# A change to a kernel

A Trainium2 kernel in Tile. Each change is traced through the code before it is run; then its result is given, and at the end why.

## The inputs

From the reference program:

~~~python
D_MODEL = 1024
BATCH = 1
SEQ = 1024
DEPTH = 1
GRID_W = 64
CTX_LEN = 256
D_MIX = D_MODEL
RET_DIM = 64
RET_WIDTH = D_MIX // 2
RET_HEADS = RET_WIDTH // RET_DIM
RWKV_DIM = 64
RWKV_WIDTH = D_MIX - RET_WIDTH
RWKV_HEADS = RWKV_WIDTH // RWKV_DIM
DECAY_LORA = 64
ICLR_LORA = 64
GATE_LORA = 128
CHUNK = 128
CONV_W = 3
N_EXPERTS = 16
EC_CAPACITY = 2
D_EXPERT = D_MODEL
ROPE_BASE = 10000.0
NORM_EPS = 1e-6
RWKV_GN_EPS = 64e-5
RET_COLS = 5 * RET_WIDTH
RWKV_SPLITS = (RWKV_WIDTH, RWKV_WIDTH, RWKV_WIDTH, DECAY_LORA, DECAY_LORA, ICLR_LORA, GATE_LORA, GATE_LORA)
RWKV_COLS = sum(RWKV_SPLITS)
D_IN = RET_COLS + RWKV_COLS
CHUNK_2 = 64
Q_BLOCK = 128
MAX_STREAM_OFFSET = 65536
LRU_WIDTH = D_MODEL
LRU_BLOCKS = 8
CONV_WIDTH = 4
LRU_C = 8.0
ATTN_HEADS = 8
ATTN_HEAD_DIM = D_MODEL // (2 * ATTN_HEADS)
ATTN_V_DIM = 2 * ATTN_HEAD_DIM
ATTN_QK_WIDTH = ATTN_HEADS * 2 * ATTN_HEAD_DIM
ATTN_WIDTH = ATTN_HEADS * ATTN_V_DIM
ROPE_THETA = 500000.0
MEM_TOKENS = 256
TOP_K = 2
def setup_inputs(seed=0):
    out = dict(first_inputs(seed))
    for name, value in second_inputs(seed + 1).items():
        if name != "x":
            out[name + "_2"] = value
    return out
def setup_inputs(seed=0):
    import zlib
    import numpy as np
    out = dict(_drawn_inputs(seed))
    spreads = {}
    factors = {'lru_ba_2': 24.692,
     'lru_bx_2': 8.0,
     'q_norm_2': 3.174,
     'k_norm_2': 3.111,
     'lambda_q1_2': 8.0,
     'lambda_k1_2': 8.0,
     'subln_2': 3.581,
     'norm_cx_2': 6.627,
     'norm_mem_2': 5.928,
     'cq_norm_2': 8.0,
     'ck_norm_2': 8.0,
     'b_group_2': 30.192,
     'b_router_2': 37.12,
     'lambda_q2_2': 8.0,
     'lambda_k2_2': 8.0,
     'norm_ffn_2': 8.0}
    for name, (base, spread) in spreads.items():
        noise = np.random.default_rng([zlib.crc32(name.encode()), seed]).standard_normal(out[name].shape)
        drawn = base * np.exp(spread * noise) if base else spread * noise
        out[name] = __import__('jax').numpy.asarray(drawn.astype(out[name].dtype))
    for name, factor in factors.items():
        out[name] = (out[name] * factor).astype(out[name].dtype)
    return out
~~~

## The kernel

This version passes the check below. Parts that the changes do not touch are left out, as marked.

~~~python
import math
from contextlib import ExitStack
import numpy as np
import concourse.bass as bass
import concourse.tile as tile
from concourse import mybir
from concourse._compat import with_exitstack
F32 = mybir.dt.float32
F32R = mybir.dt.float32r
BF16 = mybir.dt.bfloat16
I32 = mybir.dt.int32
U32 = mybir.dt.uint32
# ... lines 13 to 15 left out
PSUM = bass.MemoryType.PSUM
DRAM = bass.MemoryType.DRAM
P = 128
D = 1024
# ... lines 20 to 48 left out
class Weights:
    def __init__(self, E, pool, name, width, kper, raw_bufs, hl_bufs, raw_pool=None):
        self.E, self.pool, self.name = E, pool, name
# ... lines 52 to 55 left out
    def piece(self, src, ncols, k0, nk):
        E, nc = self.E, self.E.nc
# ... lines 58 to 60 left out
        raw = self.raw_pool.tile([P, w], F32, tag=f"{self.name}_raw", bufs=self.raw_bufs, name=f"{self.name}_raw{i}")
        hi = self.pool.tile([P, w], F32R, tag=f"{self.name}_hi", bufs=self.hl_bufs, name=f"{self.name}_hi{i}")
        lo = self.pool.tile([P, w], F32R, tag=f"{self.name}_lo", bufs=self.hl_bufs, name=f"{self.name}_lo{i}")
# ... lines 64 to 75 left out
    def full(self, src, ncols, nk=KD, kper=None):
        out = []
        kper = kper or self.kper
        for k0 in range(0, nk, kper):
            hi, lo = self.piece(src, ncols, k0, min(kper, nk - k0))
# ... lines 81 to 92 left out
    nc.gpsimd.tensor_tensor(r, t, E.mhalf.to_broadcast([P, n]), op=OP.pow)
    return r
def row_norm(E, pool, x, name, sq_bufs=None):
# ... lines 96 to 103 left out
    E.const = ctx.enter_context(tc.tile_pool(name="const", bufs=1))
    E.misc = ctx.enter_context(tc.tile_pool(name="misc", bufs=2))
    E.dram = ctx.enter_context(tc.tile_pool(name="dscratch", bufs=1, space=DRAM))
    E.ident = E.const.tile([P, P], F32, name="ident")
    nc.sync.dma_start(E.ident, consts["ident"])
    E.mhalf = E.const.tile([P, 1], F32, name="mhalf")
    nc.vector.memset(E.mhalf, -0.5)
    E.ones_row = E.const.tile([1, P], F32, name="ones_row")
    nc.vector.memset(E.ones_row, 1.0)
    E.ones_col = E.const.tile([P, 1], F32, name="ones_col")
    nc.vector.memset(E.ones_col, 1.0)
def phase_mod(E, A):
    nc, tc = E.nc, E.tc
    E.mod = E.const.tile([P, KD, 2], F32, name="modcols")
    E.s1 = E.const.tile([P, KD, 2], F32, name="s1")
    E.cs = E.const.tile([P, 2, KD], F32, name="cs")
    c2 = load_cols(E, "c2", [A.b_mod[0, 0:2 * D].rearrange("(r p) -> r p", p=P),
                             A.norm_gains[0, 0].rearrange("(r p) -> r p", p=P)])
    with tc.tile_pool(name="modp", bufs=1) as pool, tc.tile_pool(name="modps", bufs=1, space=PSUM) as pp:
# ... lines 123 to 139 left out
        tp = E.ps_small.tile([P, 512], F32, tag="sm", name="modtp")
# ... lines 141 to 149 left out
    E.bcd = E.dram.tile([4, D], F32, name="bcd")
# ... lines 151 to 182 left out
def phase_h(E, A):
    nc, tc = E.nc, E.tc
    E.hTh = E.hpool.tile([P, KD, TA], F32R, name="hTh")
    E.hTl = E.hpool.tile([P, KD, TA], F32R, name="hTl")
    with tc.tile_pool(name="php", bufs=3, side="right") as pool, tc.tile_pool(name="phps", bufs=3, space=PSUM, side="right") as pp:
        for g0, gn in ((0, 4), (4, 4), (8, 2)):
# ... lines 189 to 196 left out
            for k in range(KD):
                ps = pp.tile([P, 512], F32, tag="tp", name=f"htp{g0}_{k}")
# ... lines 199 to 208 left out
                hi, lo = (a[:, k, g0 * P:g0 * P + n] for a in (E.hTh, E.hTl))
# ... lines 210 to 214 left out
def phase_in(E, A):
# ... lines 216 to 230 left out
    E.FA = [[dt(f"FA{p}{d}", [P, NC, 2, C]) for d in range(2)] for p in range(NPAIR)]
    E.FB = [[dt(f"FB{p}{d}", [P, NC, 2, C]) for d in range(2)] for p in range(NPAIR)]
    E.VC = [dt(f"VC{p}", [TA, P]) for p in range(NPAIR)]
    E.BV = [dt(f"BV{p}", [P, T]) for p in range(NPAIR)]
    E.Ld = [dt(f"Ld{g}", [64, C, C]) for g in range(5)]
    E.SGd = [dt(f"SGd{d}", [P, T]) for d in range(2)]
    Ud = [dt(f"Ud{m}", [P, TA + 4]) for m in range(16)]
    E.RD = {n: dt(f"RD{n}", [TA if n in "kv" else T, 512]) for n in "qkvfb"}
    E.PT = E.rwk.tile([P, NPAIR, 2, NC], F32, name="PT")
    with ExitStack() as st:
        wp = st.enter_context(tc.tile_pool(name="inW", bufs=1))
        ep = st.enter_context(tc.tile_pool(name="inE", bufs=3))
        up = st.enter_context(tc.tile_pool(name="inU", bufs=1))
        tp = st.enter_context(tc.tile_pool(name="inT", bufs=1))
        rp = st.enter_context(tc.tile_pool(name="inR", bufs=1))
        pp = st.enter_context(tc.tile_pool(name="inP", bufs=4, space=PSUM))
# ... lines 247 to 318 left out
        def prep(p, bi):
# ... lines 320 to 324 left out
            tl = lambda tag, bufs=1: tp.tile([P, 512], F32, tag=tag, bufs=bufs, name=f"{tag}_{nm}")
# ... lines 326 to 430 left out
        def tri(g):
            B = 32
# ... lines 433 to 446 left out
            lo, hi = slice(0, B), slice(B, C)
# ... lines 448 to 521 left out
def phase_chain(E, A):
    nc, tc = E.nc, E.tc
    G = 4
    E.Yd = E.dram.tile([P, NPAIR, 2, 16, C], F32, name="Yd")
    with ExitStack() as st:
        ld = st.enter_context(tc.tile_pool(name="chL", bufs=2))
        wk = st.enter_context(tc.tile_pool(name="chW", bufs=2))
# ... lines 529 to 549 left out
        for p in range(NPAIR):
            S = wk.tile([P, 2, 2, C], F32, tag="ST", bufs=3, name=f"S0_{p}")
            nc.gpsimd.memset(S, 0.0)
            for g in range(5):
# ... lines 554 to 557 left out
                for d in range(2):
# ... lines 559 to 623 left out
                    r1, r2 = (0, 32) if d == 0 else (32, 0)
                    for c in range(G):
                        for h in range(2):
                            b = 64 * h
                            N = UT[:, c, h, 128 * h:128 * h + 64]
                            nc.tensor.matmul(px[b + r2:b + r2 + 32, c, 0:32], N[b + r1:b + r1 + 32, r2:r2 + 32],
                                             TD[b + r1:b + r1 + 32, c, r2:r2 + 32], start=True, stop=True)
                    X = wk.tile([P, G, 32], F32, tag="Xm", name=f"X_{nm}")
                    for h in range(2):
                        b = 64 * h + r2
                        nc.vector.tensor_copy(X[b:b + 32], px[b:b + 32, :, 0:32])
                    for c in range(G):
                        for h in range(2):
                            b = 64 * h
                            nc.tensor.matmul(px[b + r1:b + r1 + 32, c, 64:96], X[b + r2:b + r2 + 32, c, :],
                                             TD[b + r2:b + r2 + 32, c, r2:r2 + 32], start=True, stop=True)
                    for h in range(2):
                        b = 64 * h + r1
                        nc.vector.tensor_copy(TD[b:b + 32, :, r2:r2 + 32], px[b:b + 32, :, 64:96])
# ... lines 643 to 670 left out
                for i in range(G):
                    pc = ps_ch.tile([P, 2, 2, C], F32, tag="ch", name=f"pc{g}{p}{i}")
                    for d in range(2):
                        c = i if d == 0 else G - 1 - i
                        if not lat:
                            for h in range(2):
                                hs = slice(64 * h, 64 * h + 64)
                                nc.tensor.matmul(pc[hs, d, h, :], GQs[d][hs, c, hs], S[hs, d, h, :], start=True, stop=False)
# ... lines 679 to 682 left out
                        nc.tensor.matmul(pc[:, d].rearrange("p h v -> p (h v)"), GQs[d][:, c, :],
                                         S[:, d].rearrange("p h v -> p (h v)"), start=True, stop=False)
# ... lines 685 to 688 left out
                    S = wk.tile([P, 2, 2, C], F32, tag="ST", bufs=3, name=f"S{g}{p}{i}")
                    if lat:
                        for d, ci in ((0, cf + i), (1, cb + G - 1 - i)):
                            nc.vector.tensor_mul(S[:, d], pc[:, d], PT4[:, p, ci, d, :].unsqueeze(2).to_broadcast([P, 2, C]))
                    else:
                        nc.gpsimd.memset(S, 0.0)
                        for d, ci in ((0, cf + i), (1, cb + G - 1 - i)):
                            for h in range(2):
                                hs = slice(64 * h, 64 * h + 64)
                                nc.vector.tensor_scalar(S[hs, d, h], pc[hs, d, h], E.PT[hs, p, d, ci:ci + 1], None, op0=OP.mult)
# ... lines 699 to 709 left out
    tp = E.rst.enter_context(tc.tile_pool(name="reT", bufs=2, side="right"))
# ... lines 711 to 726 left out
def phase_retention(E, A, tabs, others):
    nc, tc = E.nc, E.tc
    E.LatD = E.dram.tile([T, 512], F32, name="LatD")
    kp, tp, pr_, rope, dmask, qdec, vdec, cdec, qTs, kvs = tabs
# ... lines 731 to 738 left out
    for hh in range(2):
        c0 = hh * 256
        cols = slice(c0, c0 + 256)
        kty = kp.tile([P, 8 * 8 * C], F32, tag="kty", name=f"kt{hh}")
        kt = kty[:, :10 * 4 * C].rearrange("p (t h d) -> p t h d", t=10, h=4)
        kT = kp.tile([P, 8, 2, P], F32, tag="kT", name=f"kT{hh}")
        vt = kp.tile([P, 10, 4, C], F32, tag="vt", name=f"vt{hh}")
        nc.gpsimd.dma_start(kt.rearrange("p t h d -> p t (h d)"), E.RD["k"][:, cols].rearrange("(t p) f -> p t f", p=P))
        nc.gpsimd.dma_start(vt.rearrange("p t h d -> p t (h d)"), E.RD["v"][:, cols].rearrange("(t p) f -> p t f", p=P))
        for t in range(0, 8, 2):
            do_rope(kt[:, t:t + 2], t, 2, f"k{hh}_{t}")
            pk = bank(f"kTp{hh}_{t}")
# ... lines 751 to 755 left out
        KV = kp.tile([P, 2, 10, 2, C], F32, tag="KV", name=f"KV{hh}")
        for t in (8, 0, 2, 4, 6):
            vfb = tp.tile([P, 2, 4, 2, C], F32, tag="vfb", bufs=1, name=f"vfb{hh}_{t}")
            for d in range(2):
                nc.gpsimd.tensor_mul(vfb[:, :, :, d, :], vt[:, t:t + 2],
                                     vdec[:, 4 * hh:4 * hh + 4, d].unsqueeze(1).unsqueeze(3).to_broadcast([P, 2, 4, C]))
            pk = bank(f"KVp{hh}_{t}")
# ... lines 763 to 769 left out
        for d, order in ((0, (8, 9, 0, 1, 2, 3, 4, 5, 6)), (1, (9, 8, 7, 6, 5, 4, 3, 2, 1))):
            for j in range(2):
                for t0, t1 in zip(order, order[1:]):
                    nc.vector.scalar_tensor_tensor(KV[:, j, t1, d, :], KV[:, j, t0, d, :],
                                                   cdec[:, 2 * hh + j:2 * hh + j + 1], KV[:, j, t1, d, :],
                                                   op0=OP.mult, op1=OP.add)
        yt = kp.tile([P, 8 * 8 * C], F32, tag="kty", name=f"Y{hh}")
        Y = yt.rearrange("p (t h d v) -> p t h d v", t=8, h=4, d=2)
        for t in range(8):
            q = tp.tile([P, 1, 4, C], F32, tag="q", name=f"q{hh}_{t}s")
            nc.gpsimd.dma_start(q.rearrange("p o h d -> p (o h d)"), E.RD["q"][t * P:(t + 1) * P, cols])
            do_rope(q, t, 1, f"q{hh}_{t}")
            pk = bank(f"qTp{hh}_{t}")
# ... lines 783 to 785 left out
            qd = tp.tile([P, 2, 2, P], F32, tag="qd", name=f"qd{hh}_{t}")
# ... lines 787 to 793 left out
            for d in range(2):
                nc.vector.tensor_mul(qd[:, d], pkv, qdec[:, 2 * hh:2 * hh + 2, d])
            psc = bank(f"rs{hh}_{t}")
# ... lines 797 to 800 left out
            pm = tp.tile([P, 2, 2, 2, P], F32, tag="pm", bufs=1, name=f"pm{hh}_{t}")
            for j in range(2):
                for h in range(2):
                    nc.vector.tensor_mul(pm[:, j, h], sv[:, j, h].unsqueeze(1).to_broadcast([P, 2, P]),
                                         dmask[:, 4 * hh + 2 * j + h])
            yb = bank(f"y_{hh}_{t}")
# ... lines 807 to 813 left out
            sq = tp.tile([P, 8, C], F32, tag="ysq", bufs=1, name=f"ysq{hh}_{t}")
            yv = Y[:, t].rearrange("p h d v -> p (h d) v")
            nc.scalar.activation(sq, yv, AF.Square)
            ss = tp.tile([P, 8], F32, tag="yss", name=f"yss{hh}_{t}")
            nc.vector.tensor_reduce(ss, sq, axis=AX.X, op=OP.add)
            r = rstd_col(E, tp, ss, 8, 1.0 / C, 1e-6, f"yr{hh}_{t}")
            nc.vector.tensor_mul(yv, yv, r.unsqueeze(2).to_broadcast([P, 8, C]))
            g = tp.tile([P, 2, 4, C], F32, tag="gs", name=f"gs{hh}_{t}")
# ... lines 822 to 828 left out
            if t % 2:
                others.pop(0)()
def phase_out(E, A):
    nc, tc = E.nc, E.tc
    with ExitStack() as st:
        pt = st.enter_context(tc.tile_pool(name="ouP", bufs=2, space=PSUM))
        cst = st.enter_context(tc.tile_pool(name="gnC", bufs=1, side="right"))
        tp = st.enter_context(tc.tile_pool(name="gnT", bufs=2, side="right"))
        pg = st.enter_context(tc.tile_pool(name="gnP", bufs=2, space=PSUM))
        lp = st.enter_context(tc.tile_pool(name="ouL", bufs=2, side="right"))
        wp = st.enter_context(tc.tile_pool(name="ouW", bufs=1))
        py = st.enter_context(tc.tile_pool(name="gnY", bufs=1, space=PSUM))
        to = st.enter_context(tc.tile_pool(name="ouT", bufs=2))
        po = st.enter_context(tc.tile_pool(name="ouO", bufs=2, space=PSUM))
        rp = st.enter_context(tc.tile_pool(name="ouG", bufs=1))
# ... lines 844 to 856 left out
        lps = pt.tile([P, 4, P], F32, tag="tr", name="lnps")
# ... lines 858 to 860 left out
        def gates(blk):
# ... lines 862 to 864 left out
            for i in range(2):
# ... lines 866 to 868 left out
                ps = pt.tile([P, 4, P], F32, tag="tr", name=f"ltp{t}")
# ... lines 870 to 924 left out
        for k in range(KD):
            raw = wp.tile([P, D], F32, tag="raw", bufs=3, name=f"woraw{k}")
            hi = wp.tile([P, D], F32R, name=f"wohi{k}")
            lo = wp.tile([P, D], F32R, name=f"wolo{k}")
            if k < 4:
                nc.sync.dma_start(raw, wo[k * P:(k + 1) * P])
            else:
                h, q = k % 2, (k - 4) // 2 * 2
                for a in range(2):
                    nc.sync.dma_start(raw[64 * a:64 * a + 64], rw[q + a, h])
            nc.scalar.copy(hi, raw)
            nc.gpsimd.tensor_sub(lo, raw, hi)
            wts.append((hi, lo))
        g1 = bc_row(E, rp, 0, "g1row")
        s2r = bc_row(E, rp, 1, "s2row")
        sh2 = bc_row(E, rp, 2, "sh2row")
        wr = rp.tile([P, KD, 16], F32, name="wrouter")
        nc.sync.dma_start(wr, A.w_router[0].rearrange("(k p) e -> p k e", p=P))
        lg = rp.tile([P, 8, 16], F32, name="routlg")
        lp32 = rp.tile([P, 8, 32], F32, name="routp")
        nc.vector.memset(lp32, 0.0)
        def route(t, h2):
            hT = to.tile([P, KD, P], F32, tag="hT", bufs=1, name=f"h2T{t}")
            for q in range(2):
                ps = pt.tile([P, 4, P], F32, tag="tr", name=f"h2p{t}{q}")
# ... lines 950 to 952 left out
            pl = pt.tile([P, 16], F32, tag="tr", name=f"rl{t}")
# ... lines 954 to 957 left out
        for blk in range(4):
            if blk < 3:
                lT.append(gates(blk + 1))
            lTh, lTl = lT[blk]
            for t in (2 * blk, 2 * blk + 1):
# ... lines 963 to 982 left out
                pend.append((t, h2))
                if t:
                    route(*pend.pop(0))
        route(*pend.pop(0))
# ... lines 987 to 998 left out
def phase_topk(E, tp, pp):
# ... lines 1000 to 1025 left out
    ps = pp.tile([P, 2, 16], F32, name="tkps")
# ... lines 1027 to 1030 left out
def transpose_split(E, pt, x, hi, lo, name, nk=KD):
    nc = E.nc
    for q in range(0, nk, 4):
        ps = pt.tile([P, 4, P], F32, tag="tr", name=f"{name}p{q}")
        for j in range(4):
            nc.tensor.transpose(ps[:, j], x[:, (q + j) * P:(q + j + 1) * P], E.ident)
        split_hl(E, ps, hi[:, q:q + 4], lo[:, q:q + 4])
def phase_moe1(E, A):
    nc, tc = E.nc, E.tc
    with ExitStack() as st:
        wp = st.enter_context(tc.tile_pool(name="m1W", bufs=1, side="right"))
        xp = st.enter_context(tc.tile_pool(name="m1X", bufs=2, side="right"))
        tp = st.enter_context(tc.tile_pool(name="m1T", bufs=2))
        pt = st.enter_context(tc.tile_pool(name="m1P", bufs=2, space=PSUM))
# ... lines 1045 to 1047 left out
        def piece(src):
            i = cnt[0]
            cnt[0] += 1
            raw = wp.tile([P, 2, D], F32, tag="raw", bufs=10, name=f"m1r{i}")
            hi = wp.tile([P, 2, D], F32R, tag="hi", bufs=3, name=f"m1h{i}")
            lo = wp.tile([P, 2, D], F32R, tag="lo", bufs=3, name=f"m1l{i}")
            nc.sync.dma_start(raw, src.rearrange("(k p) f -> p k f", p=P))
            nc.scalar.copy(hi, raw)
            (nc.gpsimd if i < 3 else nc.vector).tensor_sub(lo, raw, hi)
            return hi, lo
        def gather(e):
            xg = xp.tile([P, D], F32, tag="xg", bufs=3, name=f"xg{e}")
            nc.gpsimd.indirect_dma_start(out=xg, out_offset=None, in_=E.h2d,
                                         in_offset=bass.IndirectOffsetOnAxis(ap=E.idx[:, e:e + 1], axis=0))
            return xg
        def down(e, hT):
            ps = [pd.tile([P, 512], F32, tag=f"d{n}", name=f"dn{e}_{n}") for n in range(2)]
            for k2 in range(4):
                hi, lo = piece(A.w_down[0, e, k2 * 256:(k2 + 1) * 256])
                for j in range(2):
                    k = 2 * k2 + j
                    for n in range(2):
                        ns = slice(n * 512, (n + 1) * 512)
                        mm3(nc, ps[n], hT[0][:, k], hT[1][:, k], hi[:, j, ns], lo[:, j, ns], k == 0, k == KD - 1)
# ... lines 1072 to 1076 left out
        def xT(e, xg):
            hi = xp.tile([P, KD, P], F32R, tag="xh", name=f"xh{e}")
            lo = xp.tile([P, KD, P], F32R, tag="xl", name=f"xl{e}")
            transpose_split(E, pt, xg, hi, lo, f"xT{e}")
            return hi, lo
        pend = None
        xgs = [gather(0), gather(1)]
        cur = xT(0, xgs[0])
        for e in range(16):
            if e + 2 < 16:
                xgs.append(gather(e + 2))
# ... lines 1088 to 1097 left out
            hh = tp.tile([P, D], F32, tag="hh", name=f"hh{e}")
            for n in range(2):
                ns = slice(n * 512, (n + 1) * 512)
                nc.scalar.activation(hh[:, ns], ps[0][n], AF.Silu)
                nc.vector.tensor_mul(hh[:, ns], hh[:, ns], ps[1][n])
            if pend is not None:
                down(*pend)
            if e + 1 < 16:
                cur = xT(e + 1, xgs[e + 1])
            hi = tp.tile([P, KD, P], F32R, tag="hTh", name=f"hTh{e}")
            lo = tp.tile([P, KD, P], F32R, tag="hTl", name=f"hTl{e}")
            transpose_split(E, pt, hh, hi, lo, f"hT{e}")
            pend = (e, (hi, lo))
        down(*pend)
def phase_res2(E, A):
    nc, tc = E.nc, E.tc
    with ExitStack() as st:
        tp = st.enter_context(tc.tile_pool(name="r2T", bufs=3))
        cp = st.enter_context(tc.tile_pool(name="r2C", bufs=1))
        xp = st.enter_context(tc.tile_pool(name="r2X", bufs=3))
        pp = st.enter_context(tc.tile_pool(name="r2P", bufs=2, space=PSUM, side="right"))
# ... lines 1119 to 1136 left out
        for t in range(8):
            if t < 7:
                rows[t + 1] = residual(t + 1)
            xs.append(normed(t, rows.pop(t)))
            if t % 2:
                norm_T(E, tp, pp, xs[t - 1:], t - 1, E.hTh, E.hTl, E.c3[:, 0:8], f"r2_{t}", nc.gpsimd)
def norm_T(E, tp, pp, xs, t0, hTh, hTl, gcol, name, low=None):
    nc = E.nc
    n = len(xs) * P
    for k in range(KD):
        ps = pp.tile([P, 512], F32, tag="tp", name=f"{name}p{k}")
# ... lines 1148 to 1154 left out
        hi = hTh[:, k, t0 * P:t0 * P + n]
        nc.scalar.copy(hi, f[:, :n])
        (low or nc.vector).tensor_sub(hTl[:, k, t0 * P:t0 * P + n], f[:, :n], hi)
def col_proj(E, pp, wts, hTh, hTl, t0, n, name, nk=KD, tag="proj"):
    ps = pp.tile([P, 512], F32, tag=tag, name=name)
    for k in range(nk):
        mm3(E.nc, ps[:, :n], wts[k][0], wts[k][1], hTh[:, k, t0:t0 + n], hTl[:, k, t0:t0 + n], k == 0, k == nk - 1)
# ... lines 1162 to 1181 left out
    E.cl = pool.tile([P, 8], F32, name="cl")
    E.ncl = pool.tile([P, 8], F32, name="ncl")
    nc.vector.tensor_scalar(E.cl, acc, -8.0, None, op0=OP.mult)
    nc.vector.tensor_scalar(E.ncl, acc, 8.0, None, op0=OP.mult)
def phase_lru(E, A):
# ... lines 1187 to 1189 left out
    with ExitStack() as st:
        wp = st.enter_context(tc.tile_pool(name="luW", bufs=1, side="right"))
        gp = st.enter_context(tc.tile_pool(name="luG", bufs=1))
        s2 = ExitStack()
        tp = s2.enter_context(tc.tile_pool(name="luT", bufs=1, side="right"))
        pp = st.enter_context(tc.tile_pool(name="luP", bufs=4, space=PSUM))
        pq = st.enter_context(tc.tile_pool(name="luQ", bufs=2, space=PSUM))
        W = Weights(E, wp, "luW", P, 8, 2, 2)
# ... lines 1198 to 1203 left out
        for m in range(KD):
# ... lines 1205 to 1208 left out
            for h in range(2):
                ps = col_proj(E, pp, wts, E.hTh, E.hTl, h * 512, 512, f"lup{m}{h}")
# ... lines 1211 to 1235 left out
            for h in range(2):
                hs = slice(h * 512, (h + 1) * 512)
                ps = col_proj(E, pp, wts, E.hTh, E.hTl, h * 512, 512, f"lgp{m}{h}")
# ... lines 1239 to 1243 left out
        tp = st.enter_context(tc.tile_pool(name="luS", bufs=1, side="right"))
        for m in range(KD):
            wts = W.full(w_in[:, 5 * D + m * P:5 * D + (m + 1) * P], P)
            s = tp.tile([P, T], F32, tag="s", bufs=2, name=f"sg{m}")
            for h in range(2):
                ps = col_proj(E, pp, wts, E.hTh, E.hTl, h * 512, 512, f"sgp{m}{h}")
                nc.scalar.activation(s[:, h * 512:(h + 1) * 512], ps, AF.Sigmoid)
            wts = W.full(A.w_lru_o_2[0, :, m * P:(m + 1) * P], P)
            for h in range(2):
                hs = slice(h * 512, (h + 1) * 512)
                ps = col_proj(E, pp, wts, gh, gl, h * 512, 512, f"ylp{m}{h}")
                nc.vector.tensor_mul(s[:, hs], s[:, hs], ps)
            nc.gpsimd.dma_start(E.mixd[m * P:(m + 1) * P], s)
def rope_setup(E, A):
    nc, tc = E.nc, E.tc
    E.ct = E.const.tile([P, 8, 8], F32, name="ropec")
    E.st = E.const.tile([P, 8, 8], F32, name="ropes")
    with tc.tile_pool(name="rs", bufs=1) as tp:
# ... lines 1262 to 1270 left out
        M = 12582912.0
# ... lines 1272 to 1287 left out
def phase_attn(E, A):
    nc, tc = E.nc, E.tc
    w_in = A.w_in_2[0]
    with ExitStack() as st:
        tp = st.enter_context(tc.tile_pool(name="atT", bufs=2))
        vp = st.enter_context(tc.tile_pool(name="atV", bufs=2))
        wp = st.enter_context(tc.tile_pool(name="atW", bufs=1))
        kp = st.enter_context(tc.tile_pool(name="atK", bufs=2))
        cp = st.enter_context(tc.tile_pool(name="atC", bufs=1))
        pp = st.enter_context(tc.tile_pool(name="atP", bufs=2, space=PSUM, side="right"))
        pt = st.enter_context(tc.tile_pool(name="atR", bufs=2, space=PSUM))
        pa = st.enter_context(tc.tile_pool(name="atS", bufs=4, space=PSUM))
        W = Weights(E, wp, "atW", 256, 2, 2, 6)
        LO, HI = slice(0, 64), slice(64, 128)
        def qk_unit(wts, u, dst, nm):
            qh, ql, ks = dst
            ps = pp.tile([P, 512], F32, tag="pj", name=f"ap{nm}")
# ... lines 1305 to 1327 left out
            def finish():
                pr = pt.tile([P, 4, P], F32, tag="tr", name=f"atr{nm}")
# ... lines 1330 to 1342 left out
        def v_unit(wts, u, v, nm):
            ps = pp.tile([P, 512], F32, tag="pj", name=f"ap{nm}")
# ... lines 1345 to 1369 left out
        def gate_units():
            hold = {}
            def unit(m, h):
                if h == 0:
                    hold[m] = W.full(w_in[:, 6 * D + m * P:6 * D + (m + 1) * P], P)
                ps = col_proj(E, pp, hold[m], E.hTh, E.hTl, h * 512, 512, f"gap{m}{h}", tag="pj")
# ... lines 1376 to 1380 left out
        def run(unit):
            f = unit()
            while pend:
                pend.pop(0)()
            if f is not None:
                pend.append(f)
        def flush():
            while pend:
                pend.pop(0)()
        state = {}
        def scores(hp, j, b):
# ... lines 1392 to 1397 left out
            nk = (b + 1) * P
            pr = tp.tile([P, 2, T], F32, tag="prob", name=f"pr{nm}")
            half = nk if nk <= 512 else 512 if nk >= 768 else nk - 256
            qs = slice(b * P, (b + 1) * P)
            for i, (n0, n1) in enumerate([(0, nk)] if nk == half else [(0, half), (half, nk)]):
# ... lines 1403 to 1408 left out
                for m in range(2):
                    if n1 == nk:
# ... lines 1411 to 1414 left out
        def weights(hp, j, b, pr):
            s = state[2 * hp + j, "st"][:, b]
            nk = (b + 1) * P
            if nk > 512:
                nc.vector.tensor_tensor(s[:, 0:2], s[:, 0:2], s[:, 4:6], op=OP.min)
            for m in range(2):
                nc.scalar.activation(pr[:, m, :nk], pr[:, m, :nk], AF.Exp, scale=-1.0, bias=s[:, m:m + 1],
# ... lines 1422 to 1424 left out
            nc.vector.scalar_tensor_tensor(pr[:, 0, :nk], pr[:, 1, :nk], s[:, 5:6], pr[:, 0, :nk], op0=OP.mult, op1=OP.add)
        def turned(hp, j, b, pr):
            nm = f"{2 * hp + j}_{b}"
            wT = tp.tile([P, 8, P], F32, tag="wT", name=f"wT{nm}")
            for k0 in range(0, b + 1, 4):
                k1 = min(b + 1, k0 + 4)
                px = pt.tile([P, 4, P], F32, tag="tr", name=f"pwT{nm}{k0}")
# ... lines 1432 to 1435 left out
        def back(hp, j, b, wT):
# ... lines 1437 to 1442 left out
            o = pt.tile([P, 4, P], F32, tag="tr", name=f"po{nm}")
# ... lines 1444 to 1448 left out
        def head_end(h):
# ... lines 1450 to 1455 left out
            def finish():
                oT = tp.tile([P, 8, P], F32, tag="wT", name=f"oT{h}")
                for q in range(2):
                    px = pt.tile([P, 4, P], F32, tag="tr", name=f"poT{h}{q}")
# ... lines 1460 to 1480 left out
        for i, (a, s) in enumerate(((A.q_norm_2, 0.125), (A.k_norm_2, 1.0))):
# ... lines 1482 to 1484 left out
            for j, (cs, lo) in enumerate(((E.ct, 0), (E.st, 8), (E.ct, 8), (E.st, 0))):
                for m in range(2):
                    nc.vector.scalar_tensor_tensor(tab[:, j, :, 2 * i + m], cs, s,
                                                   gt[:, i, lo:lo + 8].unsqueeze(1).to_broadcast([P, 8, 8]),
# ... lines 1489 to 1492 left out
        pg = pt.tile([P, 4, P], F32, tag="tr", name="gainps")
# ... lines 1494 to 1504 left out
        for n, (hp, j, b) in enumerate(steps):
# ... lines 1506 to 1530 left out
            if ends and b == 1:
                ends.pop(0)()
            if b == 7:
                ends.append(head_end(2 * hp + j))
        for f in last + ends:
            f()
def phase_mix2(E, A):
# ... lines 1538 to 1543 left out
    with ExitStack() as st:
        pp = st.enter_context(tc.tile_pool(name="mxP", bufs=3, space=PSUM))
        with ExitStack() as s2:
            op = s2.enter_context(tc.tile_pool(name="mxO", bufs=1, side="right"))
            otp = s2.enter_context(tc.tile_pool(name="mxI", bufs=3, side="right"))
            wp = s2.enter_context(tc.tile_pool(name="mxW", bufs=1, side="right"))
            tp = s2.enter_context(tc.tile_pool(name="mxT", bufs=2, side="right"))
            W = Weights(E, wp, "mxW", P, 8, 2, 2)
# ... lines 1552 to 1559 left out
            for m in range(KD):
# ... lines 1561 to 1567 left out
                for h in range(2):
                    hs = slice(h * 512, (h + 1) * 512)
                    ps = col_proj(E, pp, wts, oh, ol, h * 512, 512, f"yap{m}{h}")
# ... lines 1571 to 1573 left out
        wp = E.h3s.enter_context(tc.tile_pool(name="mwW", bufs=1, side="right"))
        E.crC = E.h3s.enter_context(tc.tile_pool(name="crC", bufs=1))
        qp = E.h3s.enter_context(tc.tile_pool(name="crQ", bufs=2))
        tp = st.enter_context(tc.tile_pool(name="mwT", bufs=2, side="right"))
        xp = st.enter_context(tc.tile_pool(name="mxX", bufs=1, side="right"))
        pt = st.enter_context(tc.tile_pool(name="mwP", bufs=2, space=PSUM))
        E.W3 = W = Weights(E, wp, "mwW", 512, 2, 2, 8, rawp)
        xs = [None] * 8
        E.hTh, E.hTl = mh, ml
        turn = lambda a, b: norm_T(E, tp, pt, xs[a:b], a, mh, ml, E.c3[:, 72:80], f"cx{a}")
# ... lines 1584 to 1595 left out
        E.cross_q = project, pj
        wout = [W.full(A.w_out_2[0, :, n * 512:(n + 1) * 512], 512) for n in range(2)]
        for n in range(2):
# ... lines 1599 to 1601 left out
            for t in range(8):
# ... lines 1603 to 1606 left out
                ps = pp.tile([P, 512], F32, tag="proj", name=f"wo2{n}{t}")
# ... lines 1608 to 1617 left out
        E.qs = {0: project(0), 1: project(1)}
# ... lines 1619 to 1629 left out
def phase_mem(E, A):
    nc, tc = E.nc, E.tc
    with ExitStack() as st:
        tp = st.enter_context(tc.tile_pool(name="meT", bufs=1))
        wp = st.enter_context(tc.tile_pool(name="meW", bufs=1))
        pp = st.enter_context(tc.tile_pool(name="meP", bufs=3, space=PSUM))
# ... lines 1636 to 1639 left out
        for t in range(2):
# ... lines 1641 to 1649 left out
            xs.append(x)
        for k in range(KD):
            ps = pp.tile([P, 512], F32, tag="tp", name=f"memT{k}")
# ... lines 1653 to 1656 left out
        for n in range(2):
            w = wp.tile([P, KD, 512], F32, tag="w", bufs=2, name=f"mew{n}")
# ... lines 1659 to 1661 left out
            for t in range(2):
                ps = pp.tile([P, 512], F32, tag="tp", name=f"mkv{n}{t}")
# ... lines 1664 to 1670 left out
                keys.append(kn)
        for t, kn in enumerate(keys):
# ... lines 1673 to 1681 left out
            pr = pp.tile([P, 512], F32, tag="tp", name=f"mkT{t}")
# ... lines 1683 to 1685 left out
def phase_cross(E, A):
    nc, tc = E.nc, E.tc
    with ExitStack() as st:
        cp = E.crC
        tp = st.enter_context(tc.tile_pool(name="crT", bufs=2))
        pt = st.enter_context(tc.tile_pool(name="crR", bufs=2, space=PSUM))
        ps_ = st.enter_context(tc.tile_pool(name="crS", bufs=3, space=PSUM))
        pl_ = st.enter_context(tc.tile_pool(name="crL", bufs=1, space=PSUM))
        project, pp = E.cross_q
        E.r2 = Route2(E, E.r2p, pl_)
# ... lines 1696 to 1705 left out
        def scores(t, q):
            pr = pt.tile([P, 4, P], F32, tag="tr", name=f"cqT{t}")
# ... lines 1708 to 1712 left out
            for g in range(2):
# ... lines 1714 to 1724 left out
                ws.append(p_)
            return ws
        def values(t, ws):
            pT = tp.tile([P, 4, 2, P], F32, tag="pT", bufs=1, name=f"cpT{t}")
            for g in range(2):
                pr = pt.tile([P, 4, P], F32, tag="tr", name=f"cpTp{t}{g}")
# ... lines 1731 to 1742 left out
        def output(t, oh, ol):
            x = tp.tile([P, D], F32, tag="x", bufs=2, name=f"x4_{t}")
            nc.sync.dma_start(x, E.x3d[sl(t)])
            for n in range(2):
                ns = slice(n * 512, (n + 1) * 512)
                ps = pp.tile([P, 512], F32, tag="pj", name=f"co{t}{n}")
# ... lines 1749 to 1756 left out
        def route(t, x):
            hT = tp.tile([P, KD, P], F32, tag="hT", bufs=1, name=f"h3T{t}")
            for q in range(2):
                pr = pt.tile([P, 4, P], F32, tag="tr", name=f"h3p{t}{q}")
# ... lines 1761 to 1768 left out
            stages.append(E.r2.logits(t, lg))
# ... lines 1770 to 1774 left out
        for t in range(11):
            if 0 < t < 7:
                qs[t + 1] = project(t + 1)
            if 0 < t < 9:
                os_[t - 1] = values(t - 1, ws.pop(t - 1))
            advance()
            if t < 8:
                ws[t] = scores(t, qs.pop(t))
            advance()
            if 1 < t < 10:
                xs[t - 2] = output(t - 2, *os_.pop(t - 2))
            advance()
            if t > 2:
                route(t - 3, xs.pop(t - 3))
        while stages:
            advance()
        E.r2.first()
NE2 = 32
NXB = 15
class Route2:
    def __init__(self, E, tp, pp):
        nc = E.nc
        t_ = lambda shape, n, dt=F32: tp.tile(shape, dt, name=n)
        self.E, self.tp, self.pp = E, tp, pp
        self.iota = t_([P, P], "iota")
        nc.gpsimd.dma_start(self.iota, E.consts["iota"])
        self.tok = t_([P, 9], "tokid")
        nc.gpsimd.dma_start(self.tok, E.consts["tokid"])
        self.tri, self.ones = t_([P, P], "tri", BF16), t_([P, P], "ones", BF16)
        nc.gpsimd.dma_start(self.tri, E.consts["tri"])
        nc.gpsimd.memset(self.ones, 1.0)
        self.eid, self.pj, self.wgt = t_([P, 8, 2], "eid"), t_([P, 8, 2], "pj"), t_([P, 8, 2], "wgt")
        self.cm = t_([P, 9, 32], "cm", BF16)
        nc.gpsimd.memset(self.cm[:, 0], 0.0)
        self.slot, self.swt = t_([P, 32], "slots"), t_([P, 32], "slotw")
        nc.gpsimd.memset(self.slot, -1.0)
        nc.gpsimd.memset(self.swt, 0.0)
        self.g8 = t_([P, 8], "g8")
        nc.gpsimd.memset(self.g8, -3.0e38)
    def logits(self, t, lg):
        E, nc = self.E, self.E.nc
        t_ = lambda shape, n, dt=F32: self.tp.tile(shape, dt, tag="rt" + n, name=f"rt{n}{t}")
        nc.vector.tensor_copy(self.g8[:, 0:4], lg[:, 0:4])
        v, i = t_([P, 8], "v"), t_([P, 8], "i", U32)
        nc.vector.max(v, self.g8)
        nc.vector.max_index(i, v, self.g8)
        gi = t_([P, 1], "gi")
        nc.vector.tensor_copy(gi, i[:, 0:1])
        oh, em, el, ev = t_([P, 4], "oh"), t_([P, 4, 8], "em"), t_([P, 8], "el"), t_([P, 8], "ev")
# ... lines 1824 to 1827 left out
        k = t_([P, 8], "k", U32)
# ... lines 1829 to 1832 left out
        O, M = t_([P, 2, 32], "O"), t_([P, 32], "M", BF16)
        nc.vector.tensor_tensor(O, self.iota[:, 0:32].unsqueeze(1).to_broadcast([P, 2, 32]),
                                eid.unsqueeze(2).to_broadcast([P, 2, 32]), op=OP.is_equal)
        nc.vector.tensor_add(M, O[:, 0], O[:, 1])
        yield
        pos = self.pp.tile([P, 32], F32, tag="lg", name=f"pos{t}")
# ... lines 1839 to 1842 left out
        op = t_([P, 2, 32], "op")
        nc.vector.tensor_mul(op, O, pos.unsqueeze(1).to_broadcast([P, 2, 32]))
        nc.vector.tensor_reduce(pj, op, axis=AX.X, op=OP.add)
        S, R = t_([P, 2, P], "S"), t_([P, 2, 2, 32], "R")
        nc.vector.tensor_tensor(S, self.iota.unsqueeze(1).to_broadcast([P, 2, P]), pj.unsqueeze(2).to_broadcast([P, 2, P]),
                                op=OP.is_equal)
        nc.vector.tensor_scalar(R[:, 0], O, self.tok[:, t:t + 1], None, op0=OP.mult)
        nc.vector.tensor_add(self.cm[:, t + 1], self.cm[:, t], M)
        ge, gs, e1, sm = t_([P, 4], "ge"), t_([P, 1], "gs"), t_([P, 1], "e1"), t_([P, 1], "sm")
        nc.vector.tensor_scalar(ge, lg[:, 0:4], v[:, 0:1], None, op0=OP.subtract)
        nc.scalar.activation(ge, ge, AF.Exp, accum_out=gs)
        nc.vector.tensor_sub(e1, ev[:, 1:2], ev[:, 0:1])
        nc.scalar.activation(e1, e1, AF.Exp)
        nc.vector.scalar_tensor_tensor(sm, e1, 1.0, gs, op0=OP.add, op1=OP.mult)
        w = self.wgt[:, t]
        nc.vector.reciprocal(w[:, 0:1], sm)
        nc.vector.tensor_mul(w[:, 1:2], w[:, 0:1], e1)
        yield
        ps = self.pp.tile([P, 2, 32], F32, tag="lg", name=f"slot{t}")
        for c, acc in enumerate((self.slot, self.swt)):
            if c:
                nc.vector.tensor_mul(R[:, 1], O, w.unsqueeze(2).to_broadcast([P, 2, 32]))
            for j in range(2):
                nc.tensor.matmul(ps[:, c], S[:, j], R[:, c, j], start=(j == 0), stop=(j == 1))
            nc.vector.tensor_add(acc, acc, ps[:, c])
    def tables(self, slot, swt, n, dst):
        E, nc = self.E, self.E.nc
        gid, did, wt = dst
        nc.vector.tensor_scalar(gid, slot, 0.0, None, op0=OP.max)
        nc.vector.tensor_copy(wt, swt)
        un = self.tp.tile([P, 32], F32, tag="rtun", name=f"rtun{n}")[:, 0:n]
        nc.vector.tensor_scalar(un, slot, -0.5, self.tok[:, 8:9], op0=OP.is_lt, op1=OP.mult)
        nc.vector.scalar_tensor_tensor(did, slot, 0.0, un, op0=OP.max, op1=OP.add)
# ... lines 1876 to 1882 stand in the diff
        cnt = pp.tile([P, 32], F32, tag="tr", name="cnt")
# ... lines 1884 to 1890 stand in the diff
        xb, ob = t_([P, 32], "xb"), t_([P, 32], "ob")
        nc.vector.memset(ob, 1.0)
# ... lines 1893 to 1899 stand in the diff
        nc.vector.tensor_scalar(E.xe, xf, float(NE2 - 1), None, op0=OP.min)
        eid, pj = (a.rearrange("p t j -> p (t j)") for a in (self.eid, self.pj))
        k, kc, row = t_([P, 16], "kblk"), t_([P, 16, 7], "kcmp"), t_([P, 16], "krow")
        nc.vector.tensor_tensor(kc, pj.unsqueeze(2).to_broadcast([P, 16, 7]), th.unsqueeze(1).to_broadcast([P, 16, 7]),
# ... lines 1904 to 1910 stand in the diff
        blk = t_([P, 16], "kb")
# ... lines 1912 to 1918 stand in the diff
                             self.tok[:, 0:8].unsqueeze(2).unsqueeze(3).to_broadcast([P, 8, 2, NXB]))
# ... lines 1920 to 1926 stand in the diff
                nc.tensor.matmul(ps.rearrange("p a b -> p (a b)"), S[:, i - i0], R[:, i].rearrange("p a b -> p (a b)"),
                                 start=(i == 0), stop=(i == 15))
        slot = t_([P, NXB], "kslot")
        nc.vector.tensor_scalar(slot, ps[:, 0], -1.0, None, op0=OP.add)
        self.tables(slot, ps[:, 1], NXB, (E.gid2, E.did2, E.swt2))
def phase_moe2(E, A):
    nc, tc = E.nc, E.tc
    with ExitStack() as st:
        rp = st.enter_context(tc.tile_pool(name="m2R", bufs=1))
        tp = st.enter_context(tc.tile_pool(name="m2T", bufs=2, side="right"))
        wp = st.enter_context(tc.tile_pool(name="m2W", bufs=1, side="right"))
        fp = st.enter_context(tc.tile_pool(name="m2F", bufs=1, side="right"))
        pt = st.enter_context(tc.tile_pool(name="m2P", bufs=2, space=PSUM))
        pg = st.enter_context(tc.tile_pool(name="m2G", bufs=2, space=PSUM))
        pd = st.enter_context(tc.tile_pool(name="m2D", bufs=1, space=PSUM))
        cnt = [0]
# ... lines 1943 to 1949 stand in the diff
            nc.scalar.copy(hi, raw)
# ... lines 1951 to 1963 stand in the diff
            ps = [pg.tile([P, 512], F32, tag=f"g{n}", name=f"m2g{nm}_{n}") for n in range(2)]
            for k2 in range(4):
                wh, wl = piece(wgu(k2))
                for j in range(2):
                    k = 2 * k2 + j
                    for n in range(2):
                        ns = slice(n * 512, (n + 1) * 512)
# ... lines 1971 to 1977 stand in the diff
        def down(wd, h, col, wcol, nm):
            ps = [pd.tile([P, 512], F32, tag=f"d{n}", name=f"m2d{nm}_{n}") for n in range(2)]
            for k2 in range(2):
                wh, wl = piece(wd(k2))
                for j in range(2):
                    k = 2 * k2 + j
# ... lines 1984 to 2002 stand in the diff
            def inputs():
                if e + 1 < NE2:
# ... lines 2005 to 2011 stand in the diff
        down(WD(last), turn(h, 4, f"h{last}"), E.did[:, last:NE2], E.swt[:, last:NE2], last)
        _, (nx,) = nc.values_load_multi_w_load_instructions(E.nx[0:1, 0:1], min_val=0, max_val=NXB)
        with tc.If(nx > 0):
            with tc.For_i(0, nx, 1) as i:
                e = nc.sync.value_load(E.xe[0:1, bass.ds(i, 1)], min_val=0, max_val=NE2 - 1)
                col = tp.tile([P, 2], I32, tag="xcol", name="xcol")
                wcol = tp.tile([P, 1], F32, tag="xwt", name="xwt")
                nc.vector.tensor_copy(col[:, 0:1], E.gid2[:, bass.ds(i, 1)])
                nc.vector.tensor_copy(col[:, 1:2], E.did2[:, bass.ds(i, 1)])
                nc.vector.tensor_copy(wcol, E.swt2[:, bass.ds(i, 1)])
                xg = gather(col[:, 0:1], "x")
                wg = lambda k2: A.w_gate_up_2[0, bass.ds(e, 1), k2 * 256:(k2 + 1) * 256].rearrange("o k f -> (o k) f")
                wd = lambda k2: A.w_down_2[0, bass.ds(e, 1), k2 * 256:(k2 + 1) * 256].rearrange("o k f -> (o k) f")
                h = gate_up(wg, turn(xg, KD, "xx"), "x")
                down(wd, turn(h, 4, "hx"), col[:, 1:2], wcol, "x")
        for i, q in enumerate((nc.sync, nc.scalar)):
            q.dma_start(E.out[i * 512:(i + 1) * 512], E.x4d[i * 512:(i + 1) * 512])
def alloc2(E):
    dt = lambda n, s, d=F32: E.dram.tile(s, d, name=n)
    for n in ("x2d", "mixd", "sgad", "otd", "x3d", "h3d"):
        setattr(E, n, dt(n, [D, D]))
    E.x4d = dt("x4d", [T + P, D])
def setup2(E, A, tk):
    nc, tc = E.nc, E.tc
    rows = lambda a: a.rearrange("(r p) -> r p", p=P)
    with tc.tile_pool(name="pssm2", bufs=1, space=PSUM) as E.ps_small:
        E.c3 = load_cols(E, "c3", [rows(A.norm_mix_2[0]), A.conv_w_2[0].rearrange("j (r p) -> (j r) p", p=P)] +
                         [rows(a[0]) for a in (A.conv_b_2, A.lru_ba_2, A.lru_bx_2, A.lru_lambda_2, A.norm_cx_2, A.norm_mem_2)])
    E.mkT = E.const.tile([P, 4, TC], F32, name="mkT")
    E.mv = E.const.tile([P, 2, 512], F32, name="mv")
# ... lines 2042 to 2044 left out
def block2(E, A):
# ... lines 2046 to 2048 left out
        E.hTh = hp.tile([P, KD, T], F32R, name="hT2h")
        E.hTl = hp.tile([P, KD, T], F32R, name="hT2l")
# ... lines 2051 to 2053 left out
    for x, n in (("", NE2), ("2", NXB)):
        setattr(E, "gid" + x, ct("gid" + x, [P, n], I32))
        setattr(E, "did" + x, ct("did" + x, [P, n], I32))
        setattr(E, "swt" + x, ct("swt" + x, [P, n]))
    E.nx = ct("nx", [1, 1], I32)
    E.xe = ct("xe", [1, NXB], I32)
# ... lines 2060 to 2067 left out
    E.x1d, E.h2d, E.accd = dt("x1d"), dt("h2d"), dt("accd")
    E.Td = [E.dram.tile([64, C, C], F32, name=f"Td{g}") for g in range(5)]
    E.gv = E.const.tile([P, 16], F32, name="gv")
    E.idx = E.const.tile([P, 16], I32, name="idx")
# ... lines 2072 to 2082 left out
    E.const = ctx.enter_context(tc.tile_pool(name="const2", bufs=1))
    with tc.tile_pool(name="ap", bufs=1) as ap_:
        E.affT = ap_.tile([64, T // 2], F32, name="affT")
# ... lines 2086 to 2092 left out
    E = Env()
    E.tc, E.nc, E.ctx, E.consts = tc, tc.nc, ctx, consts
    setup(E, consts)
    alloc2(E)
    E.out = out
    first(E, A)
    block2(E, A)
def shape_constants():
# ... lines 2101 to 2118 left out
    R=np.stack([np.concatenate([cs,cs],1),np.concatenate([-sn,sn],1)],1)
    c['rope']=np.ascontiguousarray(R.reshape(8,128,2,64).transpose(1,0,2,3))
# ... lines 2121 to 2146 left out
def kernel(**inputs):
# ... lines 2148 to 2156 left out
    for name in _INS:
        setattr(A, name, dram(f"in_{name}_dram", inputs[name]))
# ... lines 2159 to 2164 left out
~~~

## The check

Each version is built for the chip and then run in the instruction-level simulator with its race detector on. The run must end, and the outputs must be finite and agree with the reference within bounds. A version can fail by a data race, a semaphore race, a deadlock, NaN or inf, wrong values, a read of memory that it has not written, or a refusal by the build. The simulator fills memory that was never written with NaN and refuses most reads of bytes that still belong to an earlier tile. Tile gives a tile its slot at its first write; tiles of one tag take their slots in the order in which the code first writes them, while other ready work may be reordered; a deadlock over slots is found when the kernel is built.

## Change 1, to the kernel above

~~~diff
--- before.py
+++ after.py
@@ -1876,7 +1876,7 @@
     def first(self):
         E = self.E
         self.tables(self.slot, self.swt, NE2, (E.gid, E.did, E.swt))
-    def further(self, tp, pp):
+    def further(self, tp, bp, pp):
         E, nc = self.E, self.E.nc
         t_ = lambda shape, n, dt=F32: tp.tile(shape, dt, name=n)
         iota = self.iota
@@ -1884,7 +1884,12 @@
         nc.tensor.matmul(cnt, self.ones, self.cm[:, 8], start=True, stop=True)
         th = t_([P, 7], "th")
         nc.vector.tensor_scalar(th, iota[:, 1:8], float(P), None, op0=OP.mult)
-        nb, nbc = t_([P, 32], "nb"), t_([P, 32, 7], "nbc")
+        big = bp.tile([P, D], F32, tag="y", bufs=1, name="further")
+        R = big[:, 0:32 * NXB].rearrange("p (i c n) -> p i c n", i=16, c=2)
+        eq = big[:, 32 * NXB:48 * NXB].rearrange("p (i n) -> p i n", i=16)
+        nbc = big[:, 48 * NXB:48 * NXB + 224].rearrange("p (e n) -> p e n", e=32)
+        wide = lambda n: bp.tile([P, 512], F32, tag="hh", bufs=1, name=n)
+        nb = t_([P, 32], "nb")
         nc.vector.tensor_tensor(nbc, cnt.unsqueeze(2).to_broadcast([P, 32, 7]), th.unsqueeze(1).to_broadcast([P, 32, 7]),
                                 op=OP.is_gt)
         nc.vector.tensor_reduce(nb, nbc, axis=AX.X, op=OP.add)
@@ -1893,7 +1898,7 @@
         nc.vector.tensor_tensor_scan(xb, ob, nb, 0.0, op0=OP.mult, op1=OP.add)
         nc.vector.tensor_sub(ob, xb, nb)
         nc.vector.tensor_copy(E.nx, xb[0:1, 31:32])
-        xe, xf = t_([1, NXB, 32], "xe"), t_([1, NXB], "xf")
+        xe, xf = wide("xe")[0:1, 0:NXB * 32].rearrange("p (n e) -> p n e", n=NXB), t_([1, NXB], "xf")
         nc.vector.tensor_tensor(xe, xb[0:1].unsqueeze(1).to_broadcast([1, NXB, 32]),
                                 iota[0:1, 0:NXB].unsqueeze(2).to_broadcast([1, NXB, 32]), op=OP.is_le)
         nc.vector.tensor_reduce(xf, xe, axis=AX.X, op=OP.add)
@@ -1904,7 +1909,7 @@
                                 op=OP.is_ge)
         nc.vector.tensor_reduce(k, kc, axis=AX.X, op=OP.add)
         nc.vector.scalar_tensor_tensor(row, k, -float(P), pj, op0=OP.mult, op1=OP.add)
-        O = t_([P, 16, 32], "kone")
+        O = wide("kone").rearrange("p (i e) -> p i e", i=16)
         nc.vector.tensor_tensor(O, iota[:, 0:32].unsqueeze(1).to_broadcast([P, 16, 32]),
                                 eid.unsqueeze(2).to_broadcast([P, 16, 32]), op=OP.is_equal)
         nc.vector.tensor_mul(O, O, ob.unsqueeze(1).to_broadcast([P, 16, 32]))
@@ -1912,7 +1917,6 @@
         nc.vector.tensor_reduce(blk, O, axis=AX.X, op=OP.add)
         nc.vector.tensor_add(blk, blk, k)
         nc.vector.tensor_mul(blk, blk, kc[:, :, 0])
-        eq, R = t_([P, 16, NXB], "keq"), t_([P, 16, 2, NXB], "kR")
         nc.vector.tensor_tensor(eq, iota[:, 1:NXB + 1].unsqueeze(1).to_broadcast([P, 16, NXB]),
                                 blk.unsqueeze(2).to_broadcast([P, 16, NXB]), op=OP.is_equal)
         nc.vector.tensor_mul(R[:, :, 0].rearrange("p (t j) n -> p t j n", j=2), eq.rearrange("p (t j) n -> p t j n", j=2),
@@ -1920,7 +1924,7 @@
         nc.vector.tensor_mul(R[:, :, 1], eq, self.wgt.rearrange("p t j -> p (t j)").unsqueeze(2).to_broadcast([P, 16, NXB]))
         ps = pp.tile([P, 2, NXB], F32, tag="tr", name="xslots")
         for i0 in range(0, 16, 4):
-            S = tp.tile([P, 4, P], F32, tag="kS", name=f"kS{i0}")
+            S = wide(f"kS{i0}").rearrange("p (i r) -> p i r", i=4)
             nc.vector.tensor_tensor(S, iota.unsqueeze(1).to_broadcast([P, 4, P]),
                                     row[:, i0:i0 + 4].unsqueeze(2).to_broadcast([P, 4, P]), op=OP.is_equal)
             for i in range(i0, i0 + 4):
@@ -1943,7 +1947,7 @@
         def piece(src):
             i = cnt[0]
             cnt[0] += 1
-            raw = (rp if i % 10 < 8 else wp).tile([P, 2, D], F32, tag="raw", bufs=8 if i % 10 < 8 else 2, name=f"m2r{i}")
+            raw = (rp if i % 13 < 9 else wp).tile([P, 2, D], F32, tag="raw", bufs=9 if i % 13 < 9 else 4, name=f"m2r{i}")
             hi = wp.tile([P, 2, D], F32R, tag="hi", bufs=3, name=f"m2h{i}")
             lo = wp.tile([P, 2, D], F32R, tag="lo", bufs=3, name=f"m2l{i}")
             nc.sync.dma_start(raw, src.rearrange("(k p) f -> p k f", p=P))
@@ -1951,13 +1955,13 @@
             (nc.gpsimd if i < 3 else nc.vector).tensor_sub(lo, raw, hi)
             return hi, lo
         def gather(col, nm):
-            xg = tp.tile([P, D], F32, tag="xg", bufs=3, name=f"m2x{nm}")
+            xg = tp.tile([P, D], F32, tag="xg", name=f"m2x{nm}")
             nc.gpsimd.indirect_dma_start(out=xg, out_offset=None, in_=E.h3d,
                                          in_offset=bass.IndirectOffsetOnAxis(ap=col, axis=0))
             return xg
         def turn(x, nk, nm):
-            hi = tp.tile([P, nk, P], F32R, tag=f"th{nk}", name=f"m2th{nm}")
-            lo = tp.tile([P, nk, P], F32R, tag=f"tl{nk}", name=f"m2tl{nm}")
+            hi = tp.tile([P, nk, P], F32R, tag=f"th{nk}", bufs=nk // 4, name=f"m2th{nm}")
+            lo = tp.tile([P, nk, P], F32R, tag=f"tl{nk}", bufs=nk // 4, name=f"m2tl{nm}")
             transpose_split(E, pt, x, hi, lo, f"m2T{nm}", nk)
             return hi, lo
         def gate_up(wgu, x, nm, between=()):
@@ -1971,7 +1975,7 @@
                         mm3(nc, ps[n], x[0][:, k], x[1][:, k], wh[:, j, ns], wl[:, j, ns], k == 0, k == KD - 1)
                 if k2 < len(between):
                     between[k2]()
-            h = tp.tile([P, 512], F32, tag="hh", name=f"m2h_{nm}")
+            h = tp.tile([P, 512], F32, tag="hh", bufs=1, name=f"m2h_{nm}")
             nc.scalar.activation(h, ps[0], AF.Silu)
             nc.vector.tensor_mul(h, h, ps[1])
             return h
@@ -1984,19 +1988,19 @@
                     for n in range(2):
                         ns = slice(n * 512, (n + 1) * 512)
                         mm3(nc, ps[n], h[0][:, k], h[1][:, k], wh[:, j, ns], wl[:, j, ns], k == 0, k == 3)
-            y = tp.tile([P, D], F32, tag="y", name=f"m2y{nm}")
+            y = tp.tile([P, D], F32, tag="y", bufs=1, name=f"m2y{nm}")
             for n in range(2):
                 nc.scalar.activation(y[:, n * 512:(n + 1) * 512], ps[n], AF.Copy, scale=wcol)
             nc.gpsimd.indirect_dma_start(out=E.x4d, out_offset=bass.IndirectOffsetOnAxis(ap=col, axis=0),
                                          in_=y, in_offset=None, compute_op=OP.add)
         WG = lambda e: (lambda k2: A.w_gate_up_2[0, e, k2 * 256:(k2 + 1) * 256])
         WD = lambda e: (lambda k2: A.w_down_2[0, e, k2 * 256:(k2 + 1) * 256])
-        xgs = [gather(E.gid[:, e:e + 1], e) for e in range(3)]
+        xgs = [gather(E.gid[:, e:e + 1], e) for e in range(2)]
         xT, hT = {0: turn(xgs[0], KD, "x0")}, {}
         h = None
         for e in range(NE2):
-            if e + 3 < NE2:
-                xgs.append(gather(E.gid[:, e + 3:e + 4], e + 3))
+            if e + 2 < NE2:
+                xgs.append(gather(E.gid[:, e + 2:e + 3], e + 2))
             def hidden():
                 if h is not None:
                     hT[e - 1] = turn(h, 4, f"h{e - 1}")
@@ -2005,7 +2009,7 @@
                     xT[e + 1] = turn(xgs[e + 1], KD, f"x{e + 1}")
             h = gate_up(WG(e), xT.pop(e), e, (hidden, inputs))
             if e == 3:
-                E.r2.further(fp, pt)
+                E.r2.further(fp, tp, pt)
             if e:
                 down(WD(e - 1), hT.pop(e - 1), E.did[:, e - 1:e], E.swt[:, e - 1:e], e - 1)
         last = NE2 - 1
~~~

### Trace

1. Hunks in order, with what each touches.
   - `further` gains `bp`.
   - `big` is a `[P, D]` tile, tag `"y"`, bufs=1. It carries `R`, `eq` and `nbc`. `wide` makes `[P, 512]` tiles, tag `"hh"`, bufs=1.
   - `xe` becomes a view of `wide("xe")`.
   - `O` becomes a view of `wide("kone")`.
   - The old `eq, R` allocation is removed.
   - `S` becomes `wide(f"kS{i0}")`, four tiles.
   - `raw` rotates 9 slots in `rp` and 4 in `wp`, by `i % 13`.
   - `xg` takes the pool default, 2 bufs.
   - `th{nk}`/`tl{nk}` get `nk // 4` bufs: 2 for nk=8, 1 for nk=4.
   - `h` (tag `"hh"`) goes to bufs=1.
   - `y` goes to bufs=1.
   - Gathers run two ahead.
   - The call becomes `E.r2.further(fp, tp, pt)`, so `bp` is the m2T pool, the one that holds `h` and `y`.

2. Ranges inside `big` (1024 fp32 columns). `R` is 0:480, and 16·2·15 = 480. `eq` is 480:720, and 16·15 = 240. `nbc` is 720:944, and 32·7 = 224. They are disjoint and end before 1024. `xe` needs 15·32 = 480 of 512 columns, `kone` 16·32 = 512, and `kS` 4·128 = 512. All the shapes fit.

3. Who writes before the first read? `nbc` is written by the `is_gt` compare before the reduce. `eq` is written by `is_equal` before both `R` multiplies. `R[:, :, 0]` and `R[:, :, 1]` are both written before the matmuls. `xe` is written on partition 0 only and reduced there only. No unwritten bytes are read, and all are fp32 Vector operands in SBUF.

4. Raw rotation. i = 0..8 go to `rp` with 9 slots, i = 9..12 to `wp` with 4, and i = 13 is back in `rp` slot 0. Each raw is released once `nc.scalar.copy(hi, raw)` and the subtraction have read it, both right after the load. The rotation is sound.

5. Space. Raw adds 3 tiles of 8192 bytes = 24576. Savings: xg 4096, th4 and tl4 2048 each, hh 2048, y 4096, together 14336. From `fp`: xe 1920, kone 2048, keq 960, kR 1920, nbc 896, kS 2048, together 9792. The net is +448 bytes per partition before padding. The full total rests on pools in unprinted lines and cannot be formed; the growth is small.

6. `xg` with 2 slots. Before the loop x0 and x1 are gathered and x0 is turned. At e=0, x2 takes x0's slot, whose reader `turn(xgs[0], ...)` came earlier. At e=3, x5 takes x3's slot, and x3 was turned by `inputs` at e=2. At e=29 the gather of x31 follows the turn of x29 at e=28, and no further one comes. Closed by the order of `inputs` and the next gather.

7. `th4`/`tl4` with one slot. hT[2] is written by `hidden` at e=3 and read by `down(2)` at e=3. hT[3] is written at e=4, after that. The readers of the old tile precede the writer of the new one on every trip, the last `turn(h, 4, f"h{last}")` included.

8. `h` with one slot, ordinary trips. At e=1, `hidden` runs inside `gate_up` after k2=0 and transposes h0. Only after the k2 loop is the new h1 written by the Silu activation, so h0's reader comes first. Trip 2 and trip 31 are alike. With nothing else on the tag, one slot would suffice.

9. Does `further` put anything else on that tag while an `h` lives? At e=3, `h = gate_up(WG(e), xT.pop(e), e, (hidden, inputs))` returns h3, written into the only `"hh"` slot. `hidden` of that trip transposed h2, not h3. Then `if e == 3: E.r2.further(fp, tp, pt)` runs. h3's sole remaining reader is `hT[e - 1] = turn(h, 4, ...)` in `hidden` at e=4, later in the code. Between them stand the first writes of xe, kone, kS0, kS4, kS8 and kS12, all tag `"hh"`, bufs=1, same pool. So xe's first write waits for h3's release, which needs the h3 transposes.

10. Could the h3 transposes be scheduled ahead of xe, since other ready work may be reordered? They write a tile from `pt`: `ps = pt.tile([P, 4, P], F32, tag="tr", ...)` in `transpose_split`. `further` receives the same `pt` as `pp` and takes `cnt` and `ps = pp.tile([P, 2, NXB], F32, tag="tr", name="xslots")`. Tag `"tr"` is first written in code order: ..., cnt, xslots, m2Th3p0. The h3 transpose is therefore held until the first write of xslots.

11. What does that first write of xslots need? It is the matmul at i=0 with `S[:, i - i0]`, so kS0 must be written. kS0 has tag `"hh"` and comes after kone and xe, which wait for h3's release. The circle is: h3 released → m2Th3p0 written → xslots written → kS0 written → xe written → h3 released. The two `"tr"` banks do not help, because the order within the tag holds the transpose back, not a lack of banks. Nothing in the circle is timing-dependent.

12. Did the earlier code have this edge? There xe, kone and kS lived in `fp` under their own tags, so xslots needed nothing from m2T. The diff creates the edge itself.

13. `big` on tag `"y"`. At e=3 the earlier y tiles (y0, y1) are followed by their scatter DMAs in `down(0)` and `down(1)`, so the slot frees. y2 in `down(2)` comes after `big`'s last reader, the xslots matmuls. Alone this is fine; here it also stays blocked behind the circle.

14. The dynamic loop takes one xg, one y and one hh per trip, with h turned before the next trip. No new conflict appears.

15. Weighing. Ranges, lifetimes of y, xg, th4 and the raw rotation all close. The `"hh"` slot held by h3 across `further` closes a circle with the `"tr"` order on every schedule, and it is found while slots are allotted, before any value exists. The forecast is a deadlock over slots reported at the build.

Verdict before the run: it deadlocks (chance of passing: 4 in 100).

### Result

The version deadlocked.

~~~text
DeadlockException: Deadlock detected!
Tile m2x7_33100 (needed by I-33103, InstDMACopy from kernel.py::1959) is waiting for a slot of tag 'xg' of pool 'm2T' (bufs=2); all of that tag's slots are held by m2x5_32733, m2x6_32950.
Tile m2y2_32944 (needed by I-32945, InstActivation from kernel.py::1993) is waiting for a slot of tag 'y' of pool 'm2T' (bufs=1); all of that tag's slots are held by further_32843.
Tile xe_32853 (needed by I-32855, InstTensorTensor from kernel.py::1902) is waiting for a slot of tag 'hh' of pool 'm2T' (bufs=1); all of that tag's slots are held by m2h_3_32836.
Tile m2h29_33134 (needed by I-33137, InstTensorCopy from kernel.py::1954) is waiting for a slot of tag 'hi' of pool 'm2W' (bufs=3); all of that tag's slots are held by m2h26_33059, m2h27_33077, m2h28_33107.
Tile m2r42_33467 (needed by I-33470, InstDMACopy from kernel.py::1953) is waiting for a slot of tag 'raw' of pool 'm2R' (bufs=9); all of that tag's slots are held by m2r29_33133, m2r30_33167, m2r31_33185, m2r32_33208, m2r33_33226, m2r34_33256, m2r39_33376, m2r40_33406, m2r41_33433.
Tile m2r48_33617 (needed by I-33620, InstDMACopy from kernel.py::1953) is waiting for a slot of tag 'raw' of pool 'm2W' (bufs=4); all of that tag's slots are held by m2r35_33283, m2r36_33317, m2r37_33335, m2r38_33358.
If the tiles on a line above must be live at the same time, raise bufs= for their tag or give some of them another tag.
  line 2165, in kernel: with tile.TileContext(nc) as tc:
~~~

## Trying a fix

Steps 9 to 11 found this fault. The message's `xe_32853` waits for the single `hh` slot held by `m2h_3_32836`, h3 of the trace. `m2y2_32944` waits behind `further_32843`, as step 13 expected; the `xg`, `hi` and `raw` lines are work queued behind the same circle.

~~~diff
--- before.py
+++ after.py
@@ -2008,7 +2008,8 @@
                 if e + 1 < NE2:
                     xT[e + 1] = turn(xgs[e + 1], KD, f"x{e + 1}")
-            h = gate_up(WG(e), xT.pop(e), e, (hidden, inputs))
-            if e == 3:
-                E.r2.further(fp, tp, pt)
+            def tables():
+                if e == 3:
+                    E.r2.further(fp, tp, pt)
+            h = gate_up(WG(e), xT.pop(e), e, (hidden, inputs, tables))
             if e:
                 down(WD(e - 1), hT.pop(e - 1), E.did[:, e - 1:e], E.swt[:, e - 1:e], e - 1)
~~~

At e=3 `tables` runs after `hidden` has turned h2 and before h3 is written, so xe, kone and the kS tiles take the `hh` slot between them. On `tr`, cnt and xslots follow the turns of h2 and x4. The `y` order stays y1, big, y2. No bytes are added. The remaining risks are the space total, which rests on unprinted lines, and a fault hidden behind the deadlock; both seem moderate. Chance of passing: 85 in 100.

The patched version passed the check.

The run confirms that the circle over `hh` and `tr` is gone and that the space fits; the patched version was not run on a chip. The patch cures the fault for the check and keeps every hunk of the change. It gives up some overlap: the first write of h3 now waits for the matmuls that read kS12. No other printed call borrows `hh` while an h lives.

## Why change 1 failed

The deciding rule comes from the stated check: tiles of one tag are first written in code order, so a free bank of `tr` cannot let a later transpose pass `xslots`. Before the change `xe`, `kone` and the `kS` tiles lay in `fp` under tags of their own. `xslots` then waited for nothing that h3 held, and h3 could stay live across `further`.

On a chip. The build stops while the instructions are being ordered, so no program exists and nothing reaches a chip.

The trace in hindsight. The forecast was right, by the real cause; steps 9 to 11 decided it. The message shows the `hh` wait but does not name `tr`; that link is read from the code. That `big` on tag `y` is fine alone, as step 13 has it, is borne out by the patched version, which keeps it there and passed.

Step 6 says "no further one comes" after the gather of x31. False: `gather(col[:, 0:1], "x")` in the `For_i` takes an `xg` slot too, as step 14 counts. It is harmless because x30 and x31 are turned before it.

The recounts hold: 24576 added, 14336 plus 9792 saved, net 448 bytes. The patched version leaves those tiles unchanged and passed, so the space total that step 5 left open fits.

To carry over. When temporaries are moved onto another tag, list which tiles can hold all of that tag's slots at the call. Then check whether the remaining readers of such a tile wait, through data or through the order of first writes of another tag, for something that itself needs one of the borrowed slots.
